# A change to a kernel

A Trainium2 kernel in raw Bass. Each change is traced through the code before it is run; then its result is given, and at the end why.

## The inputs

From the reference program:

~~~python
D_MODEL = 1024
BATCH = 1
SEQ = 512
DEPTH = 1
D_MIX = D_MODEL
D_REC = D_MIX // 2
D_ATT = D_MIX - D_REC
N_LRU_BLOCKS = 8
LRU_BLOCK = D_REC // N_LRU_BLOCKS
LRU_C = 8.0
CONV_WIDTH = 4
HEAD_DIM = 64
N_HEADS = D_ATT // HEAD_DIM
DILATED_PATTERNS = ((128, 1), (512, 4), (2048, 16))
ROPE_THETA = 10000.0
NORM_EPS = 1e-6
NEG_INF = -1e30
D_IN_PROJ = 2 * D_REC + 4 * D_ATT
SPLIT_IDX = (D_REC, 2 * D_REC, 2 * D_REC + D_ATT, 2 * D_REC + 2 * D_ATT, 2 * D_REC + 3 * D_ATT)
DEPTH_2 = 2
GRID_W = 64
CTX_LEN = 256
Q_BLOCK = 128
EPS = 1e-6
N_MOD = 6
A_HEADS = D_MODEL // 256
A_VDIM = 2 * HEAD_DIM
B_HEADS = D_MODEL // 128
B_KV_HEADS = B_HEADS // 4
B_GROUP = B_HEADS // B_KV_HEADS
A_Q = A_HEADS * 2 * HEAD_DIM
A_K = A_HEADS * 2 * HEAD_DIM
A_V = A_HEADS * A_VDIM
B_Q = B_HEADS * HEAD_DIM
B_K = B_KV_HEADS * HEAD_DIM
B_V = B_KV_HEADS * HEAD_DIM
EVEN_SPLITS = [A_Q, A_Q + A_K, A_Q + A_K + A_V, A_Q + A_K + A_V + B_Q, A_Q + A_K + A_V + B_Q + B_K]
MLA_NOPE = 64
def setup_inputs(seed=0):
    out = dict(first_inputs(seed))
    for name, value in second_inputs(seed + 1).items():
        if name != "x":
            out[name + "_2"] = value
    return out
def setup_inputs(seed=0):
    import zlib
    import numpy as np
    out = dict(_drawn_inputs(seed))
    spreads = {}
    factors = {'conv_b': 4.05,
     'b_rg_a': 8.0,
     'b_rg_x': 8.0,
     'b_ada_2': 4.578,
     'norm_mix_2': 3.808,
     'a_qk_norm_2': 6.244,
     'diff_lambda_2': 4.528,
     'a_subln_2': 2.972,
     'b_qk_norm_2': 8.0,
     'mla_q_norm_2': 8.0,
     'mla_kv_norm_2': 5.1,
     'mla_qk_norm_2': 8.0}
    for name, (base, spread) in spreads.items():
        noise = np.random.default_rng([zlib.crc32(name.encode()), seed]).standard_normal(out[name].shape)
        drawn = base * np.exp(spread * noise) if base else spread * noise
        out[name] = __import__('jax').numpy.asarray(drawn.astype(out[name].dtype))
    for name, factor in factors.items():
        out[name] = (out[name] * factor).astype(out[name].dtype)
    return out
~~~

## The kernel

This version passes the check below. Parts that the changes do not touch are left out, as marked.

~~~python
from contextlib import ExitStack
import numpy as np
import concourse.bass as bass
from concourse import mybir
ALU = mybir.AluOpType
ACT = mybir.ActivationFunctionType
F32 = mybir.dt.float32
FR = mybir.dt.float32r
I32 = mybir.dt.int32
U32 = mybir.dt.uint32
AX = mybir.AxisListType.X
D = 1024
# ... lines 13 to 86 left out
    def wait_ge(self, name, *key):
        if name == "read":
            b, v = self.c.bank[key]
            name = f"read{b}"
        elif name == "full":
            name = f"full{self.c.bank[key][0]}"
            v = self.c.value(name, key)
        else:
            v = self.c.value(name, key)
        if self.seen.get(name, 0) < v:
            self.e.wait_ge(self.c.sem(name), v)
            self.seen[name] = v
# ... lines 99 to 111 left out
def program(nc, T, out, known):
    ctx = ExitStack()
    with ctx:
        C = Counts(nc, ctx, known)
        v, s, g, pe, sp = nc.vector, nc.scalar, nc.gpsimd, nc.tensor, nc.sync
        V, S, G, P, Q = (Engine("V", v, C), Engine("S", s, C), Engine("G", g, C), Engine("P", pe, C),
                         Engine("Q", sp, C))
        K = Banks(P, C)
        arena = nc.sbuf_tensor("AR", [128, 207 * 256], F32)
        AR = arena.__enter__()
        arena.__exit__(None, None, None)
        ctx.enter_context(nc.sbuf_tensor("gap0", [128, 15280], F32))
        RQ = ctx.enter_context(nc.sbuf_tensor("RQ", [128, 512], FR))
        ctx.enter_context(nc.sbuf_tensor("gap2", [128, 336], F32))
        RK = []
        for j in range(6):
            ctx.enter_context(nc.sbuf_tensor(f"gapk{j}", [128, 512], F32))
            RK.append(ctx.enter_context(nc.sbuf_tensor(f"RK{j}", [128, 512], FR)))
# ... lines 130 to 144 left out
        GB = [AR[:, (24 + 4 * i) * 256:(28 + 4 * i) * 256] for i in range(4)] + [AR[:, 103 * 256:107 * 256]]
        MS = Region(40, 4)
        RB0, RB1 = (AR[:, (44 + 4 * i) * 256:(48 + 4 * i) * 256] for i in range(2))
        M = Region(52, 11)
        XN0, H0, F0 = 63 * 256, 87 * 256, 111 * 256
# ... lines 150 to 153 left out
        HT6 = AR[:, H0:H0 + 24 * 256].rearrange("p (c t) -> p c t", c=8)
        HT4 = AR[:, H0:H0 + 16 * 256].rearrange("p (c t) -> p c t", c=8)
# ... lines 156 to 168 left out
        rows, rowsc = AR[0:NROWS - 24, H0:H0 + 128], AR[0:24, H0 + 256:H0 + 384]
        WAX = AR[:, H0 + 4096:H0 + 5120].rearrange("p (a c n) -> p a c n", a=2, c=4)
        pos_i = AR[0:4, H0 + 5120:H0 + 5248].bitcast(I32)
        pos_f = AR[0:4, H0 + 5248:H0 + 5376]
        dlam = AR[:, H0 + 5376:H0 + 5632]
        COL = M.take(NROWS)
        brows = AR[0:48, H0 + 128:H0 + 256]
        prows = AR[0:6, F0 + 8192:F0 + 9216]
        sl = AR[:, H0 + 5632:H0 + 5888].rearrange("p (k m) -> p k m", m=32)
# ... lines 178 to 197 left out
        def add(key, src, shape, slot):
            LOAD_AT[key] = (slot, len(users[slot]), shape)
            users[slot].append(key)
            LOADS.append((key, src))
        def cyc(key, src, shape, slots):
            n = rr[tuple(slots)] = rr.get(tuple(slots), -1) + 1
# ... lines 204 to 210 stand in the diff
                for h in hs:
# ... lines 212 to 219 stand in the diff
                if (nm, l) == ("down", 0):
                    src = src.rearrange("(s p c) n -> p s (c n)", s=2, c=2)
                else:
                    src = src.rearrange("(p c) n -> p (c n)", c=4)
                cyc((nm, l, e, h), src, (4, 1024), ten if l else eight)
        def expert_loads(l):
            expert_load("gate", l, 0)
            for e in range(16):
                expert_load("up", l, e)
                if e < 15:
                    expert_load("gate", l, e + 1)
                expert_load("down", l, e)
        ada_loads(-1, [0, 1], two + [2, 3])
        for i in range(6):
            colchunk(("win", i), T["w_in"][0], i * 512, i * 512 + 512, two)
        ada_loads(-1, [2], two)
        ada_loads(0, [0, 1, 2], two)
        colchunk(("wout", 0), T["w_out"][0], 0, 512, [2])
# ... lines 238 to 247 stand in the diff
        add(("kvup",), T["w_kv_up_2"][0], (1, 2048), 0)
        add(("qup",), T["w_q_up_2"][0].rearrange("(c p) n -> p c n", p=128), (2, 1536), 1)
        ada_loads(1, [3], [6, 2], (0,))
        for i in range(2):
            colchunk(("outo", i), T["w_out_odd_2"][0], i * 512, i * 512 + 512, two)
        ada_loads(1, [3], [6, 2], (1,))
        ada_loads(1, [4], [3, 7])
        expert_loads(1)
        def weight(key):
            slot, _, (k, n) = LOAD_AT[key]
            return SLOT[slot][:, 0:k * n].rearrange("p (c n) -> p c n", c=k)
        def weight_wait(e, key):
            e.wait_ge(f"w{LOAD_AT[key][0]}", key)
        def slot_freed(e, slot, key):
            kind = key[0]
            if kind == "ada":
                e.wait_ge("full", "ada", key[1], key[2], key[3])
# ... lines 265 to 270 left out
            elif kind == "oute":
                e.wait_ge("full", "oute", key[1], 5)
# ... lines 273 to 304 left out
        ADA_NO = {a: i for i, a in enumerate(ADA)}
        BIAS_ROW = [a for a in ADA if a[1] in (2, 5)]
        BIAS_COL = [a for a in ADA if a[1] in (0, 1)]
        BIAS_PERM = [a for a in ADA if a[1] in (3, 4)]
        def ada_groups(l, j):
            if l < 0:
# ... lines 311 to 324 stand in the diff
            if (l, j) == (1, 5):
                Q.wait_ge("rb0", 1)
            if n:
                Q.wait_ge("read", "ada", *BIAS_ROW[n - 1], 1)
# ... lines 329 to 334 left out
        def pe_ada_mm(l, j, h, b, k0=0, k1=8):
            if k0 == 0:
                K.fill(b, "ada", l, j, h)
                weight_wait(P, ("ada", l, j, h))
                P.wait_ge("silu", "c" if l < 0 else "c2")
            w = weight(("ada", l, j, h))
            for k in range(k0, k1):
                c0 = 32 * (k % 4)
                m = pe.matmul(bank(b)[c0:c0 + 32, :], (sl if l < 0 else sl2)[:, k, :], w[:, k, :], start=(k < 4),
                              stop=(k >= 4), tile_position=(0, c0))
            if k1 == 8:
                m.then_inc(*K.full("ada", l, j, h))
        def pe_ada_end(l, j, b, b2=None):
            P.wait_ge("d2", "x")
            P.wait_ge("read", "ada", l, j, 0)
            P.wait_ge("read", "ada", l, j, 1)
            if j in (2, 5):
                for n, (gi, si, np_) in enumerate(ada_groups(l, j)):
                    for h in range(2):
                        b_ = K.fill(b2 if b2 and h else b, "adab", l, j, gi, h)
                        pe.matmul(bank(b_)[0:np_, :], sel[:, 128 * si:128 * si + np_], row_mem(l, j)[:, 512 * h:512 * h + 512],
                                  start=True, stop=True).then_inc(*K.full("adab", l, j, gi, h))
            else:
                for hf, b_ in enumerate((b, b2)):
                    K.fill(b_, "adat", l, j, hf)
                    for k in range(4 * hf, 4 * hf + 4):
                        m = pe.transpose(bank(b_)[:, 128 * (k % 4):128 * (k % 4) + 128],
                                         row_mem(l, j)[:, perm(k) if j > 2 else slice(128 * k, 128 * k + 128)], ident)
# ... lines 363 to 369 stand in the diff
            V.wait_ge("full", "ada", l, j, h)
            src, dst = bank(V.bank_of(("ada", l, j, h))), row_mem(l, j)[:, 512 * h:512 * h + 512]
            if j in (2, 5):
                V.wait_ge("bias", l, j)
                v.tensor_tensor(dst, RB0[:, 512 * h:512 * h + 512], src, ALU.add).then_inc(*V.read("ada", l, j, h))
            else:
                v.tensor_copy(dst, src).then_inc(*V.read("ada", l, j, h))
        def dve_ada_end(l, j):
            Mm = 1 if l < 0 else 2
            if j in (2, 5):
                for gi, si, np_ in ada_groups(l, j):
                    for h in range(2):
                        dst = GB[gi][0:np_, 512 * h:512 * h + 512]
                        V.wait_ge("full", "adab", l, j, gi, h)
                        src = bank(V.bank_of(("adab", l, j, gi, h)))[0:np_, :]
                        if l < 0:
                            V.wait_ge("d2", "x")
                            v.tensor_tensor(dst, src, dst, ALU.mult).then_inc(*V.read("adab", l, j, gi, h))
                        else:
                            v.tensor_copy(dst, src).then_inc(*V.read("adab", l, j, gi, h))
                return
            if (l, j) in ((0, 0), (0, 1)):
                V.wait_ge("read", "hT", "n1", 7, 0)
            if (l, j) in ((1, 0), (1, 1)):
                V.wait_ge("read", "hT", "ne", 7, 0)
                V.wait_ge("read", "hT", "nc", 7, 0)
            if (l, j) in ((1, 3), (1, 4)):
                V.wait_ge("x0T", 15)
            V.wait_ge("read", "bcol")
            V.wait_ge("read", "pcol")
            bcol_ = PCOL[:, :, BIAS_PERM.index((l, j))] if j > 2 else BCOL[:, BIAS_COL.index((l, j)), :]
            for hf in range(2):
                V.wait_ge("full", "adat", l, j, hf)
                v.tensor_reduce(MC[j][:, 4 * hf:4 * hf + 4, 0:Mm],
                                bank(V.bank_of(("adat", l, j, hf))).rearrange("p (k g m) -> p k m g", k=4, g=4)[:, :, 0:Mm, :],
                                AX, ALU.add).then_inc(*V.read("adat", l, j, hf))
            for hf in range(2):
                V.wait_ge("read", "adat", l, j, hf)
            v.tensor_tensor(MC[j][:, :, 0:Mm], MC[j][:, :, 0:Mm], bcol_.unsqueeze(2).broadcast_to([128, 8, Mm]), ALU.add)\
                .then_inc(*V.up("mcol", l, j))
            if j in (1, 4):
                gcol = PCOL[:, :, 4 + l] if j == 4 else col("norm_pre", 0, 8) if l < 0 else col("norm_mix_2", 8 * l, 8)
                V.wait_ge("mcol", l, j)
                for m_ in range(Mm):
                    v.scalar_tensor_tensor(MG[j][:, :, m_], MC[j][:, :, m_], 1.0, gcol, ALU.add, ALU.mult)\
                        .then_inc(*V.up("mod", l, j, m_))
        def pe_ada(l, j, b):
            pe_ada_mm(l, j, 0, b)
            pe_ada_mm(l, j, 1, 13 - b)
            pe_ada_end(l, j, b, 13 - b)
        def dve_ada(l, j):
            dve_ada_row(l, j, 0)
            dve_ada_row(l, j, 1)
            dve_ada_end(l, j)
        NORM = {"n1": (X, XN6, 4, 0, -1, (0, 1)), "nc": (CX, XN6[:, 4:6, :], 2, 4, 0, (0, 1)),
                "ne": (X, XN6, 4, 0, 0, (0, 1)), "m0": (XALL, XN6, 6, 0, 0, (3, 4)),
                "no": (XALL, XN6, 6, 0, 1, (0, 1)), "m1": (XALL, XN6, 4, 0, 1, (3, 4))}
        HTP = {"n1": [(0, 4, 0)], "nc": [(4, 2, 1)], "ne": [(0, 4, 0)], "m0": [(0, 4, 0), (4, 2, 1)],
# ... lines 428 to 431 left out
        def act_norm(tag):
            src, xn, nt = NORM[tag][0:3]
            for j in range(nt):
                junk = xn[:, j, :]
                if tag in ("m0", "m1"):
                    junk = AR[:, H0 + 5120:H0 + 6144]
                    S.wait_ge("res", MLAST[NORM[tag][4]], OUTP[MLAST[NORM[tag][4]]] + j)
                    if j:
                        S.wait_ge("sq", tag, j - 1)
                if tag == "no":
                    S.wait_ge(f"xr{j}", 0)
                if tag == "n1":
                    S.wait_ge(f"dx{j}", 0)
                s.activation(junk, src[:, j, :], ACT.Square, accum_out=SSQ[tag][:, j:j + 1])\
# ... lines 446 to 453 stand in the diff
        def dve_norm(tag, behind_first=None):
            src, xn, nt = NORM[tag][0:3]
            V.wait_ge("sq", tag, nt - 1)
            dve_rstd_a(tag, SSQ[tag], 1.0 / D)
            dve_rstd_b(tag)
            V.wait_ge("rs", tag)
            for j in range(0, nt, 2):
                v.tensor_scalar(xn[:, j, :], src[:, j, :], RS[tag][1][:, j:j + 1], None, ALU.mult)\
                    .then_inc(*V.up("xn_v", tag, j))
                if j == 0 and behind_first:
                    behind_first()
# ... lines 465 to 475 left out
        def pe_hT(tag, behind=None, chunks=(0, 8)):
            n = chunks[0] * len(HTP[tag])
            xn_wait(P, tag)
            for c in range(*chunks):
                for pi, (j0, nj, m_) in enumerate(HTP[tag]):
                    b = K.fill(((4, 5, 2, 3) if tag in ("m0", "m1") else (4, 5, 6, 7))[n % 4], "hT", tag, c, pi)
                    n += 1
                    for j in range(nj):
                        m = pe.transpose(bank(b)[:, 128 * j:128 * j + 128],
                                         XN6[:, j0 + j, perm(c) if tag in ("m0", "m1") else
# ... lines 486 to 495 left out
        def dve_hT(tag):
# ... lines 497 to 499 left out
            for c in range(8):
                for pi, (j0, nj, m_) in enumerate(HTP[tag]):
# ... lines 502 to 507 left out
        def act_hT(tag):
# ... lines 509 to 511 left out
            for c in range(8):
                for pi, (j0, nj, m_) in enumerate(HTP[tag]):
# ... lines 514 to 521 left out
        class Attn:
            def __init__(self, tag, units, Pb, Pt, masked=False, fill=(), fills=None, Rb=None):
                self.tag, self.units, self.Pb, self.Pt, self.masked = tag, units, Pb, Pt, masked
                self.Rb = Rb
                self.mx, self.den, self.rd = st(16), st(8), st(8)
                self.mixed = bool(units[-1].get("mix"))
                n = len(units)
                rest, self.fill = list(fill), []
                for i in range(n):
                    k = -(-len(rest) // (n - i))
                    self.fill.append(rest[:k])
                    rest = rest[k:]
                if fills is not None:
                    self.fill = [fills.get(i, []) for i in range(n)]
                for i, u in enumerate(units):
                    r_ = u.get("row")
                    if r_ is not None:
                        uses = qp_use[r_]
                        u["cell"] = QP[r_][len(uses) % 2]
                        n_ = 256 * r_ + 128 * (len(uses) % 2)
                        u["cellr"] = RQ[:, n_:n_ + 128]
                        u["cell_before"] = uses[-2] if len(uses) >= 2 else None
                        uses.append((tag, i))
        def pool_attn(A):
            for i, u in enumerate(A.units):
# ... lines 547 to 552 left out
        def pe_scores(A, i):
# ... lines 554 to 563 left out
            if u.get("khl"):
                at = 0
                for n0, n1, *parts in u["khl"]:
                    for n_, kk_ in enumerate(parts):
# ... lines 568 to 589 left out
        def pe_attn(A, fill=None):
            n = len(A.units)
            for step in range(n + 4):
                if step < n:
                    pe_scores(A, step)
                i = step - 2
                if 0 <= i < n and not A.units[i].get("skip"):
                    pe_turn_p(A, i)
                i = step - 3
                if 0 <= i < n and not A.units[i].get("skip"):
                    u = A.units[i]
                    nn = u["nk"] // 128
                    b = K.fill(6 + (i // 2 if A.mixed else i) % 2, "pv", A.tag, i)
                    P.wait_ge("read", "tr", A.tag, i)
                    u["vready"](P)
                    ptc = A.Pt[i % len(A.Pt)]
                    for k in range(nn):
                        m = pe.matmul(bank(b)[:, 0:128], ptc[:, 128 * k:128 * k + 128], u["v"](k), start=(k == 0),
                                      stop=(k == nn - 1))
                    m.then_inc(*K.full("pv", A.tag, i))
                i = step - 4
                if 0 <= i < n:
                    for it in A.fill[i]:
                        fill(it)
        def act_exp(A, i):
# ... lines 615 to 622 left out
            if i >= 8:
                S.wait_ge("rd", A.tag, i - 8 + (i % 2 == 0 and A.Rb is not None))
# ... lines 625 to 628 left out
        def act_attn(A, fill=None):
            n = len(A.units)
            for step in range(n + 4):
                i = step - 1
                if A.mixed and 0 <= i < n and A.units[i].get("mix"):
                    pc = A.Pb[i % len(A.Pb)]
                    S.wait_ge("mixr", A.tag, i)
                    S.wait_ge("read", "sc", A.tag, i)
                    s.activation(pc[:, 0:A.units[i]["nk"]], pc[:, 0:A.units[i]["nk"]], ACT.Copy,
                                 scale=A.rd[:, i % 8:i % 8 + 1]).then_inc(*S.up("mixs", A.tag, i))
                if step < n:
                    act_exp(A, step)
                i = step - 2
                if 0 <= i < n and i % 2 == 0 and not A.units[i].get("skip"):
                    nk = A.units[i]["nk"]
                    if i >= len(A.Pt):
                        S.wait_ge("full", "pv", A.tag, i - len(A.Pt))
                    S.wait_ge("full", "tr", A.tag, i)
                    s.copy(A.Pt[i % len(A.Pt)][:, 0:nk], psf[:, 2048:2048 + nk]).then_inc(*S.read("tr", A.tag, i))
                i = step - 4
                if 0 <= i < n:
                    for it in A.fill[i]:
                        fill(it)
        def dve_max(A, i):
            u = A.units[i]
            nk, p0 = u["nk"], 2 * (i % 2)
            nm = A.mx[:, i % 8:i % 8 + 1]
# ... lines 656 to 659 left out
            if A.masked:
# ... lines 661 to 666 left out
                v.tensor_scalar(nm, nm, -1.0, None, ALU.mult).then_inc(*V.up("mx", A.tag, i))
            else:
                v.tensor_reduce(nm, sc_, AX, ALU.max, negate=True).then_inc(*V.up("mx", A.tag, i))
# ... lines 670 to 677 left out
        def dve_attn(A, fill=None):
            n = len(A.units)
            for step in range(n + 4):
# ... lines 681 to 695 left out
                if 0 <= i < n and i % 2 and not A.units[i].get("skip"):
                    nk = A.units[i]["nk"]
                    k = i - (len(A.Pt) if not A.mixed else 2 * len(A.Pt))
                    if not A.mixed and i >= len(A.Pt):
                        V.wait_ge("full", "pv", A.tag, i - len(A.Pt))
                    if A.mixed and i >= 2:
                        V.wait_ge("full", "pv", A.tag, i - 2)
# ... lines 703 to 706 left out
                if 0 <= i < n and not A.units[i].get("skip"):
                    u = A.units[i]
                    b, vo, dv = V.bank_of(("pv", A.tag, i)), u.get("vo", 0), u["dv"]
                    V.wait_ge("full", "pv", A.tag, i)
                    if A.mixed:
                        v.tensor_copy(u["out"], bank(b)[:, vo:vo + dv]).then_inc(*V.read("pv", A.tag, i))
                    else:
                        V.wait_ge("rd", A.tag, i)
                        v.tensor_scalar(u["out"], bank(b)[:, vo:vo + dv], A.rd[:, i % 8:i % 8 + 1], None, ALU.mult)\
                            .then_inc(*V.read("pv", A.tag, i))
# ... lines 717 to 720 left out
        def pool_pairs(A, fill=None):
# ... lines 722 to 750 left out
        def pe_pairs(A, fill=None):
            n = len(A.units)
            for step in range(n + 4):
# ... lines 754 to 765 left out
                if i % 2 and 0 <= i < n:
# ... lines 767 to 777 left out
                    m.then_inc(*K.full("pv", A.tag, i))
        def pt_free(e, A, i):
            k = i - len(A.Pt)
            if k >= 0:
                e.wait_ge("read" if k % 2 else "full", "pv", A.tag, k + 1 - k % 2)
        def act_pairs(A, fill=None):
# ... lines 784 to 797 left out
        def dve_pairs(A, fill=None):
            n = len(A.units)
            for step in range(n + 4):
# ... lines 801 to 822 left out
                if i % 2 and 0 <= i < n:
# ... lines 824 to 826 left out
                    V.wait_ge("full", "pv", A.tag, i)
                    v.tensor_tensor(A.units[i]["out"], bank(b)[:, 0:128], A.Pt[i % len(A.Pt)][:, nk:nk + 128], ALU.mult)\
                        .then_inc(*V.read("pv", A.tag, i))
        OUTP = {"oute": 6, "outo": 4}
        def ot_parts(key):
            return [(c, j0, nj) for c in range(4) for (j0, nj) in ((0, 4), (4, 2))] if key == "oute" else []
        def pe_outproj(key, O, OT):
            nts = OUTP[key]
            for k, (c, j0, nj) in enumerate(ot_parts(key)):
# ... lines 836 to 838 left out
                m.then_inc(*K.full("ot", key, k))
            n = 0
            k = len(ot_parts(key))
            if k:
                P.wait_ge("read", "ot", key, k - 1)
                P.wait_ge("read", "ot", key, k - 2)
# ... lines 845 to 854 left out
        def act_outproj(key, OT, scale_blk):
            for k, (c, j0, nj) in enumerate(ot_parts(key)):
                if k % 2 == 0:
                    S.wait_ge("full", "ot", key, k)
                    src = bank(S.bank_of(("ot", key, k)))[:, 0:128 * nj]
                    dst = OT[:, c, 128 * j0:128 * (j0 + nj)]
                    if scale_blk is not None and c < 4:
                        s.activation(dst, src, ACT.Copy, scale=scale_blk).then_inc(*S.read("ot", key, k))
                    else:
                        s.copy(dst, src).then_inc(*S.read("ot", key, k))
        def dve_outproj(key, OT, scale_blk, tmps, l):
            nts = OUTP[key]
            for k, (c, j0, nj) in enumerate(ot_parts(key)):
                if k % 2:
                    V.wait_ge("full", "ot", key, k)
                    src = bank(V.bank_of(("ot", key, k)))[:, 0:128 * nj]
                    dst = OT[:, c, 128 * j0:128 * (j0 + nj)]
                    if scale_blk is not None and c < 4:
                        v.tensor_scalar(dst, src, scale_blk, None, ALU.mult).then_inc(*V.read("ot", key, k))
                    else:
                        v.tensor_copy(dst, src).then_inc(*V.read("ot", key, k))
# ... lines 876 to 918 left out
        def sp_loads_late():
            sp.dma_start(mask, T["k_mask"]).then_inc(*Q.up("d1", "x", by=16))
            Q.wait_ge("wax0", 0)
            for a, nm in enumerate(("w_rg_a", "w_rg_x")):
                for b in range(2):
                    sp.dma_start(WAX[64 * b:64 * b + 64, a, :, 64 * b:64 * b + 64],
                                 T[nm][0].rearrange("(c b) i j -> b i c j", b=2)[b]).then_inc(*Q.up("d1", "x", by=16))
# ... lines 926 to 936 left out
        def sp_loads():
# ... lines 938 to 947 left out
            sp.dma_start(GB[0], T["norm_post"][0].partition_broadcast(128)).then_inc(*Q.up("d2", "x", by=16))
# ... lines 949 to 1065 left out
        def act_win_cols(n, dst):
            S.wait_ge("full", "ada", -1, 1, 1)
# ... lines 1068 to 1120 left out
        def act_lru(c, stage):
# ... lines 1122 to 1129 left out
            if stage == 1:
                S.wait_ge("gate", c, 0)
# ... lines 1132 to 1145 left out
        def dve_lru(c, stage):
            if stage == 0:
                for a, dst in enumerate((A2, A3)):
                    V.wait_ge("read", "lru", c, a)
                    v.tensor_scalar(dst, dst, 0.5, 0.5, ALU.mult, ALU.add).then_inc(*V.up("gate", c, a))
            if stage == 1:
                V.wait_ge("gate", c, 1)
# ... lines 1153 to 1252 left out
        def pool_wr(l):
            if l == 0:
                G.wait_ge("full", "sc", "eb", 46)
# ... lines 1256 to 1273 left out
        units = []
# ... lines 1275 to 1281 left out
        def fine(l, j):
            return [("ada", l, j, h, k) for h in range(2) for k in (0, 2, 4, 6)] + [("none",), ("ada_end", l, j)]
        fills = [("lru", i) for i in range(5)] + fine(-1, 2) + [("silu_gb", j) for j in range(4)]
# ... lines 1285 to 1291 left out
        def pe_fill1(it):
            if it == ("lru", 0):
                pe_lru(3)
            if it[0] == "ada":
                _, l, j, h, k = it
                pe_ada_mm(l, j, h, (1, 3)[h], k, k + 2)
            if it[0] == "ada_end":
                pe_ada_end(it[1], it[2], 1, 3)
            if it[0] == "ya_sq":
                K.fill(3, "yasq")
                P.wait_ge("ones", 0)
                P.wait_ge("yasq", 3)
                for j in range(4):
                    for c in range(4):
                        m = pe.matmul(bank(3)[:, 2 * j:2 * j + 2], xa[:, c, 128 * j:128 * j + 128], ones,
                                      start=(c == 0), stop=(c == 3))
                m.then_inc(*K.full("yasq"))
# ... lines 1309 to 1320 left out
        def dve_fill1(it):
            if it[0] == "lru":
                dve_lru(3, it[1])
            if it[0] == "ada" and it[4] == 6:
                dve_ada_row(it[1], it[2], it[3])
            if it[0] == "ada_end":
                dve_ada_end(it[1], it[2])
            if it[0] == "silu_gb":
                j = it[1]
                V.wait_ge("sgb_t", j)
                v.scalar_tensor_tensor(gb[:, j, :], YT[j % 2], 1.0, gb[:, j, :], ALU.add, ALU.mult)\
                    .then_inc(*V.up("sgb", j))
            if it[0] == "ya_sq":
                V.wait_ge("full", "yasq")
                v.tensor_copy(ssa, bank(3)[:, 0:8].rearrange("p (j a) -> p j a", a=2)[:, :, 0])\
                    .then_inc(*V.read("yasq"))
                V.wait_ge("read", "yasq")
                dve_rstd_a("ya", ssa, 1.0 / 512)
                dve_rstd_b("ya")
        mixb = AR[:, F0 + 6144:F0 + 10240].rearrange("p (j d) -> p j d", j=4)
        def dve_yb():
            V.wait_ge("sgb", 3)
            for i in (30, 31):
                V.wait_ge("read", "pv", "a1", i)
# ... lines 1345 to 1474 left out
        for ij in [(i, j) for i in (0, 1) for j in range(4)] + [(i, j) for i in (2, 3, 4) for j in range(6)]:
# ... lines 1476 to 1478 left out
            if ij[0] != 2:
                EVEN.append(("hn", *ij))
                behind.append(ij)
# ... lines 1482 to 1484 left out
        for k, (i, j) in enumerate(HNS):
# ... lines 1486 to 1589 left out
        Pb4 = [AR[:, H0 + 768 * i:H0 + 768 * i + 768] for i in range(4)]
        PTb = [AR[:, H0 + 3072 + 768 * i:H0 + 3840 + 768 * i] for i in range(2)]
        RbA = [AR[:, H0 + 4096 + 128 * i:H0 + 4224 + 128 * i] for i in range(2)]
        OT = AR[:, F0:F0 + 6144].rearrange("p (c t) -> p c t", c=8)
        units = []
        for j in range(6):
            k0, nk = (0, 768) if j < 4 else (512, 256)
            for h in range(4):
                for c in range(2):
                    units.append(dict(q=QK[64 * c:64 * c + 64, h, 128 * j:128 * j + 128], k=QK[:, 4 + h, k0:k0 + nk],
# ... lines 1600 to 1604 left out
        def khl(kv, p, r):
            return [(n0, n1, a[64 * r:64 * r + 64, :], QK[64 * r:64 * r + 64, 12 if kv == r else 13, n0:n1])
                    for (n0, a), n1 in zip(KHL[kv][p], (512, 768))]
        def act_khl(i):
            kv, r = i // 2, i % 2
            S.wait_ge("read", "hturn", *HTS[-1])
            S.wait_ge("read", "hturn", *HTS[-2])
            for n, (n0, n1, a, src) in enumerate(khl(kv, 0, r)):
                s.copy(a, src).then_inc(*S.up("kh", kv, r, n))
        def dve_khl(i):
            kv, r = i // 2, i % 2
# ... lines 1616 to 1622 stand in the diff
            for h in range(8):
                r = h % 2
                def kready(e):
                    QK_ready(e)
                    e.wait_ge("kl", 1, 1, 1)
                hl = [(0, 512, *(KHL[h // 4][p][0][1] for p in range(2))),
                      (0, 256, *(KHL[h // 4][p][1][1] for p in range(2)))]
                units.append(dict(q=QK[64 * r:64 * r + 64, 8 + h // 2, 128 * j:128 * j + 128],
# ... lines 1631 to 1643 stand in the diff
                S.wait_ge("read", "pv", "ea", 45)
                S.wait_ge("read", "pv", "ea", 47)
                if j:
                    S.wait_ge("sub", j - 1)
                s.activation(sq, O6[:, j, 0:512], ACT.Square).then_inc(*S.up("subsq", j))
            if it[0] == "rstd":
                act_rstd("sub")
        def dve_fillB(it):
            if it[0] == "sq":
                j = it[1]
                V.wait_ge("subsq", j)
                v.tensor_reduce(ssA[:, 4 * j:4 * j + 4], sq.rearrange("p (h f) -> p h f", f=128), AX, ALU.add)\
                    .then_inc(*V.up("sub", j))
            if it[0] == "rstd":
# ... lines 1658 to 1663 stand in the diff
                V.wait_ge("rs", "sub")
                v.tensor_tensor(o3, o3, RS["sub"][1][:, 4 * j:4 * j + 4].unsqueeze(2).broadcast_to([128, 4, 128]),
                                ALU.mult).then_inc(*V.up("subo", j))
        def dve_gsc():
            v.tensor_scalar(gsc, col("a_subln_2"), 1.0 - LAM0, None, ALU.mult).then_inc(*V.up("gsc", 0))
        tmps = [AR[:, H0 + 512 * i:H0 + 512 * i + 512] for i in range(2)]
        def pe_oute():
            P.wait_ge("subo", 5)
            P.wait_ge("read", "pv", "eb", 47)
            pe_outproj("oute", O6, OT)
        norm_mem("m0")
        MLAST = {0: "oute", 1: "outo"}
        XDRAM = {0: T["x_rows"], 1: out.rearrange("a t d -> (a t) d")}
        lt, tk = AR[:, H0 + 768:H0 + 1536], AR[0:48, H0:H0 + 512]
        vals, idxu = AR[0:48, H0 + 512:H0 + 576], AR[0:48, H0 + 576:H0 + 640].bitcast(U32)
        idxf = AR[0:48, H0 + 640:H0 + 704]
# ... lines 1680 to 1686 left out
        def pe_route(l):
            parts = HTP[f"m{l}"]
            def route(half):
                P.wait_ge("wr", l)
                hT_wait(P, f"m{l}", 4 * half + 3)
                for pi, (n0, n1) in enumerate(((0, 512), (512, 768))[0:len(parts)]):
# ... lines 1693 to 1795 left out
        def moe_order():
            o = [("turn_x", 0, 0), ("gate", 0, 0), ("gate", 0, 1), ("turn_x", 1, 0)]
# ... lines 1798 to 1879 left out
        def act_experts0():
            for kind, e, h in moe_order():
# ... lines 1882 to 1888 left out
                if kind == "turn_a":
                    if e >= 2:
                        S.wait_ge("used", ("down", 0, e - 2, 1))
# ... lines 1892 to 1897 left out
        def dve_experts0():
            yo = moe_mem(0)[1]
            mod_wait(V, "m0")
# ... lines 1901 to 1904 left out
            for kind, e, h in moe_order():
# ... lines 1906 to 1938 left out
                if kind == "down" and h == 1:
# ... lines 1940 to 1942 left out
                    for q_ in range(2):
                        p_ = slice(64 * q_, 64 * q_ + 64)
                        t = v.scalar_tensor_tensor(yo[e % 2][0:64, 512 * q_:512 * q_ + 512], bank(4)[p_, :], GT[p_, e:e + 1],
                                                   GB[3][p_, 512 * q_:512 * q_ + 512], ALU.mult, ALU.mult)
                    t.then_inc(*V.read("down0", e))
                    for q_ in range(4):
                        p_, n_ = slice(32 * q_, 32 * q_ + 32), slice(256 * q_, 256 * q_ + 256)
                        t = v.scalar_tensor_tensor(yo[e % 2][64:96, n_], bank(5)[p_, 0:256], GTC[p_, e:e + 1],
                                                   GB[4][p_, n_], ALU.mult, ALU.mult)
                    t.then_inc(*V.read("downc", e))
        xF1 = [RB0[:, 512 * i:512 * i + 512].rearrange("p (k c) -> p k c", c=64) for i in range(2)]
        aF1 = [RB1[:, 512 * i:512 * i + 512].rearrange("p (k c) -> p k c", c=128) for i in range(2)]
        ac1 = [mask, QPX]
        def pe_experts1():
            xs, _ = moe_mem(1)
            nb_ = 0
            for kind, e, h in moe_order():
# ... lines 1960 to 1973 left out
                else:
                    b = {"gate": 0, "up": 2, "down": 4}[kind] + e % 2
                    if h == 0:
                        K.fill(b, kind + "1", e)
                    if kind == "down":
# ... lines 1979 to 1981 left out
                    last = (kind, e, h) == ("down", 15, 1)
# ... lines 1983 to 1987 left out
                    for c in range(4):
                        if last and c == 2:
                            weight_wait(P, (kind, 1, e, h))
                        op = aF1[e % 2][:, c, 64 * h:64 * h + 64] if kind == "down" else xF1[e % 2][:, 4 * h + c, :]
# ... lines 1992 to 1996 left out
        def act_experts1():
            for kind, e, h in moe_order():
                if kind == "gate" and h == 1:
# ... lines 2000 to 2004 left out
                if kind == "turn_a":
                    if e >= 2:
                        S.wait_ge("used", ("down", 1, e - 2, 1))
# ... lines 2008 to 2010 left out
        def dve_experts1():
# ... lines 2012 to 2015 left out
            for kind, e, h in moe_order():
# ... lines 2017 to 2025 left out
                if kind == "gate" and h == 1:
# ... lines 2027 to 2034 left out
                if kind == "down" and h == 1:
# ... lines 2036 to 2039 left out
                    for q_ in range(2):
                        p_ = slice(64 * q_, 64 * q_ + 64)
                        t = v.scalar_tensor_tensor(yo[e % 2][:, 512 * q_:512 * q_ + 512], bank(b)[p_, :], GT[p_, e:e + 1],
                                                   GB[3][p_, 512 * q_:512 * q_ + 512], ALU.mult, ALU.mult)
# ... lines 2044 to 2073 left out
        def act_moe(l):
# ... lines 2075 to 2078 left out
            act_norm(tag)
            act_hT(tag)
            act_aff(l)
            s.preload_act_table_set("exp_and_others")
# ... lines 2083 to 2113 stand in the diff
        def sp_moe(l):
            nts = dims(l)[0]
            xn_wait(Q, f"m{l}")
            sp.dma_start(T["h_rows"][0:128 * nts, :].rearrange("(j p) d -> p j d", p=128), XN6[:, 0:nts, :])\
# ... lines 2118 to 2123 left out
        cqT = AR[:, F0:F0 + 1024].rearrange("p (c t) -> p c t", c=2)
        ckT = AR[:, F0 + 1024:F0 + 1792]
        krn = AR[:, F0 + 1792:F0 + 1984].rearrange("p (j f) -> p j f", j=6)
        TM = AR[:, F0 + 1984:F0 + 2496].rearrange("p (s j c f) -> p s j c f", s=2, j=4, c=2)
        GRP = []
        for i in range(2):
            o_ = F0 + 2496 + 6656 * i
            GRP.append((AR[0:96, o_:o_ + 2048].rearrange("p (h t) -> p h t", h=4),
# ... lines 2132 to 2143 left out
        def dve_tables_odd():
# ... lines 2145 to 2148 left out
            V.wait_ge("full", "ada", 1, 1, 0)
# ... lines 2150 to 2158 left out
        def pe_odd():
# ... lines 2160 to 2162 left out
            pe_ada_mm(1, 2, 0, 7)
            pe_ada_mm(1, 2, 1, 6)
            for j in range(6):
# ... lines 2166 to 2171 left out
                if j == 1:
                    pe_ada_end(1, 2, 7)
# ... lines 2174 to 2179 left out
            for i, (j0, nj) in enumerate(((0, 4), (4, 2))):
# ... lines 2181 to 2203 left out
        def dve_odd():
# ... lines 2205 to 2215 left out
            dve_ada_row(1, 2, 0)
            dve_ada_row(1, 2, 1)
            taken(0)
            taken(1)
            dve_ada_end(1, 2)
# ... lines 2221 to 2240 left out
            for i, (j0, nj) in enumerate(((0, 4), (4, 2))):
# ... lines 2242 to 2244 left out
            for i, (j0, j1) in enumerate(((0, 4), (4, 6))):
# ... lines 2246 to 2279 left out
        def grp_free(e, gi):
            if gi >= 2:
                e.wait_ge("full", "pv", "o", 16 * (gi - 2) + 15)
# ... lines 2283 to 2420 left out
        units, fills = [], {}
        for gi in range(4):
# ... lines 2423 to 2427 left out
            for hp in range(2):
                for j in range(4):
                    for hh in (2 * hp, 2 * hp + 1):
                        units.append(dict(q=qTg[:, hh, 128 * j:128 * j + 128], k=kTg[:, hh, :], nk=768, ready=ready,
                                          vready=vready, v=lambda k, hh=hh, Vg=Vg: Vg[:, k, 64 * hh:64 * hh + 64],
                                          out=OT4[:, 2 * gi + hp, 128 * j:128 * j + 128]))
            if gi < 3:
                for i in range(STEPS[gi + 1]):
                    fills.setdefault(max(0, 16 * gi - 2 + i), []).append(("up", gi + 1, i))
        ATO = Attn("o", units, Pb4, [RB0, RB1, GB[3]], fills=fills, Rb=RbA)
        norm_mem("m1")
        def tensor():
            pe_colc()
            pe_ada_mm(-1, 0, 0, 0)
            pe_bcols()
            pe_ada_mm(-1, 0, 1, 1)
            pe_ada_end(-1, 0, 6, 7)
            pe_ada_mm(-1, 1, 0, 2)
            pe_cols()
            pe_hT("n1", chunks=(0, 4))
            pe_ada_mm(-1, 1, 1, 3)
            pe_ada_end(-1, 1, 0, 1)
# ... lines 2450 to 2454 left out
            pe_attn(AT1, pe_fill1)
            pe_mixa(0)
            pe_mixa(1)
            pe_ybT()
# ... lines 2459 to 2465 stand in the diff
            pe_ada(1, 0, 7)
            pe_ada(1, 1, 6)
            pe_hT("no")
# ... lines 2469 to 2472 left out
            P.wait_ge("read", "pv", "o", 63)
            pe_outproj("outo", None, OT4)
            pe_moe(1)
        def vector():
# ... lines 2477 to 2479 left out
            dve_norm("n1")
            dve_ada_row(-1, 1, 0)
            dve_cols()
            dve_ada_row(-1, 1, 1)
            dve_ada_end(-1, 1)
# ... lines 2485 to 2494 left out
            dve_attn(AT1, dve_fill1)
            dve_yb()
            dve_norm("nc")
            dve_wout()
            dve_hT("nc")
            dve_x1()
            dve_norm("ne")
            dve_tables()
# ... lines 2503 to 2509 stand in the diff
            V.wait_ge("gsc", 0)
            dve_outproj("oute", OT, gsc, tmps, 0)
            dve_moe(0)
            dve_ada(1, 0)
            dve_ada(1, 1)
            dve_norm("no")
# ... lines 2516 to 2523 left out
        def scalar():
# ... lines 2525 to 2536 left out
            act_attn(AT1, act_fill1)
# ... lines 2538 to 2543 left out
            s.preload_act_table_set("natural_log_exp_and_others")
            act_grid()
            S.wait_ge("x1", 3)
# ... lines 2547 to 2553 stand in the diff
            act_outproj("oute", OT, gsc)
            act_moe(0)
            s.preload_act_table_set("natural_log_exp_and_others")
# ... lines 2557 to 2565 left out
        def gpsimd():
# ... lines 2567 to 2571 left out
            pool_attn(ATA)
            pool_pairs(ATB, lambda it: None)
            pool_outproj("oute", tmps)
# ... lines 2575 to 2579 left out
            G.wait_ge("read", "pv", "o", 63)
# ... lines 2581 to 2584 left out
        def sync():
            for i, (key, src) in enumerate(LOADS):
                slot, no, (k, n) = LOAD_AT[key]
# ... lines 2588 to 2590 left out
                    sp_loads()
                if i == 3:
                    sp_loads_rows()
                if i == 6:
# ... lines 2595 to 2601 stand in the diff
                if key == ("ada", 1, 2, 0):
                    Q.wait_ge("scat", 0, 15)
# ... lines 2604 to 2614 stand in the diff
                if slot == 6 and key[1] == 0:
                    Q.wait_ge("xw", 0)
                if key == ("ada", 1, 3, 0):
                    xn_wait(Q, "no")
                if key == ("ada", 1, 3, 1):
                    Q.wait_ge("full", "pv", "o", 47)
                    Q.wait_ge("upk", 3, 5)
                    Q.wait_ge("upU", 3, 9)
                if key == ("ada", 1, 4, 1):
                    Q.wait_ge("full", "pv", "o", 63)
                if slot == 11 and not no:
                    Q.wait_ge("full", "route", 1, 0)
                if slot == 9 and key[1] == 0:
                    Q.wait_ge("xw", 0)
                if key == ("down", 1, 0, 0):
                    Q.wait_ge("xw", 1)
                if slot == 10 and not no:
                    idx_wait(Q, 1)
                if no:
                    slot_freed(Q, slot, users[slot][no - 1])
                dst = SLOT[slot][:, 0:k * n]
                if key == ("down", 1, 15, 1):
                    sp.dma_start(dst[:, 0:2048], src[:, 0:2048]).then_inc(*Q.up("wlast", 0, by=16))
                    dst, src = dst[:, 2048:4096], src[:, 2048:4096]
                sp.dma_start(dst if len(src.shape) == 2 else dst.rearrange("p (c n) -> p c n", c=k), src).then_inc(*Q.up(f"w{slot}", key, by=16))
# ... lines 2640 to 2672 left out
~~~

## The check

Each version is built for the chip and then run in the instruction-level simulator with its race detector on. The run must end, and the outputs must be finite and agree with the reference within bounds. A version can fail by a data race, a semaphore race, a deadlock, NaN or inf, wrong values, a read of memory that it has not written, or a refusal by the build. The simulator fills memory that was never written with NaN and refuses most reads of bytes that still belong to an earlier tile. The race detector takes semaphore waits and drains, with what follows from them, as order. Queue order serves between TensorE's matmuls and transposes, except in the row-tile case below; on another engine it does not order a compute instruction's write after an earlier compute instruction's read, whatever the distance. It also counts as data races, when nothing orders them, two engines on one PSUM bank and 32-partition quadrant, reads included; two matmuls from different row tiles of one tiling mode into one bank and quadrant; and two Pool instructions in which different Q7 cores both read or both write the same 16 partitions, the cores being counted from each operand's start partition. A wait on an engine's compute instruction covers its earlier compute instructions. Most reads of SBUF or PSUM bytes last written under another tensor's name are refused, padding included.

## Change 1, to the kernel above

~~~diff
--- before.py
+++ after.py
@@ -204,7 +204,7 @@
             add(key, src, shape, slots[n % len(slots)])
         def colchunk(key, w, n0, n1, slots):
             cyc(key, w[:, n0:n1].rearrange("(c p) n -> p c n", p=128), (w.shape[0] // 128, n1 - n0), slots)
-        two, eight, ten = [0, 1], [0, 1, 2, 3, 6, 9, 4, 5], [4, 5, 0, 1, 3, 11, 9, 6, 2, 10]
+        two, eight, ten = [0, 1], [4, 5, 0, 1, 2, 3, 6, 9], [4, 5, 0, 1, 3, 11, 9, 6, 2, 10]
         def ada_loads(l, js, slots, hs=(0, 1)):
             w = T["w_ada"][0] if l < 0 else T["w_ada_2"][l]
             for j in js:
@@ -212,8 +212,6 @@
                     colchunk(("ada", l, j, h), w, j * 1024 + h * 512, j * 1024 + h * 512 + 512, slots)
         def expert_load(nm, l, e):
             for h in range(2):
-                if (nm, l, e, h) == ("up", 0, 0, 1):
-                    ada_loads(0, [5], [4, 5])
                 if (nm, l, e, h) == ("gate", 1, 1, 0):
                     ada_loads(1, [5], [6, 2])
                 src = T[f"w_exp_{nm}_2"][l, e, h * 512:h * 512 + 512, :]
@@ -238,10 +236,9 @@
         colchunk(("wout", 1), T["w_out"][0], 512, 1024, two)
         for i, (a, b) in enumerate(EVEN_CH):
             colchunk(("even", i), T["w_in_even_2"][0], a, b, two)
+        ada_loads(0, [3, 4, 5], two)
         for i in range(2):
             colchunk(("oute", i), T["w_out_even_2"][0], i * 512, i * 512 + 512, two)
-        ada_loads(0, [3], [8, 7])
-        ada_loads(0, [4], [4, 5])
         expert_loads(0)
         ada_loads(1, [0, 1, 2], [0, 1, 2, 3, 4, 5])
         colchunk(("odd",), T["w_in_odd_2"][0], 0, 416, two)
@@ -311,14 +308,16 @@
                 return [(0, 0, 128)]
             if j == 2:
                 return [(1, 0, 128), (2, 1, 128)] if l == 0 else [(2, 0, 128)]
-            return [(3, 0, 128), (4, 1, 128)] if l == 0 else [(3, 0, 128)]
+            return [(4, 1, 128), (3, 0, 128)] if l == 0 else [(3, 0, 128)]
         def ada_row_used(e, l, j):
             if j in (2, 5):
                 e.wait_ge("full", "adab", l, j, ada_groups(l, j)[-1][0], 1)
             else:
                 e.wait_ge("full", "adat", l, j, 1)
         def row_mem(l, j):
-            return AR[:, H0:H0 + 1024] if j == 4 else RB1
+            if (l, j) == (0, 5):
+                return GB[3]
+            return AR[:, H0:H0 + 1024] if (l, j) == (1, 4) else RB1
         def sp_bias(l, j):
             n = BIAS_ROW.index((l, j))
             Mm = 1 if l < 0 else 2
@@ -363,7 +362,7 @@
                     m.then_inc(*K.full("adat", l, j, hf))
         def dve_ada_row(l, j, h):
             n = ADA_NO[(l, j)]
-            if j == 4:
+            if (l, j) == (1, 4):
                 res_wait(V, MLAST[l])
             elif n:
                 ada_row_used(V, *ADA[n - 1])
@@ -446,8 +445,6 @@
                     .then_inc(*S.up("sq", tag, j))
             act_rstd(tag)
             S.wait_ge("rs", tag)
-            if tag == "m0":
-                S.wait_ge("full", "ada", 0, 3, 0)
             for j in range(1, nt, 2):
                 s.activation(xn[:, j, :], src[:, j, :], ACT.Copy, scale=RS[tag][1][:, j:j + 1])\
                     .then_inc(*S.up("xn_a", tag, j))
@@ -1616,7 +1613,21 @@
             for n, ((n0, n1, a, src), hi) in enumerate(zip(khl(kv, 1, r), khl(kv, 0, r))):
                 V.wait_ge("kh", kv, r, n)
                 v.tensor_tensor(a, src, hi[2].bitcast(F32), ALU.subtract).then_inc(*V.up("kl", kv, r, n))
-        ATA = Attn("ea", units, Pb4, PTb, fills={8 + 8 * i: [i] for i in range(4)})
+        fills = {8 + 8 * i: [("khl", i)] for i in range(4)}
+        for i, it in enumerate(fine(0, 3) + fine(0, 4)):
+            fills.setdefault(30 + i * 9 // 10, []).append(it)
+        ATA = Attn("ea", units, Pb4, PTb, fills=fills)
+        def pe_fillA(it):
+            if it[0] in ("ada", "ada_end"):
+                pe_fill1(it)
+        def act_fillA(it):
+            if it[0] == "khl":
+                act_khl(it[1])
+        def dve_fillA(it):
+            if it[0] == "khl":
+                dve_khl(it[1])
+            else:
+                dve_fill1(it)
         units = []
         for j in range(6):
             k0, nk = (0, 768) if j < 4 else (512, 256)
@@ -1631,13 +1642,16 @@
                                   khl=hl if j < 4 else hl[1:], row=r, nk=nk, ready=kready, vready=VV_ready,
                                   v=lambda k, h=h, k0=k0: VV[:, k0 // 128 + k, 512 + 64 * (h // 4):576 + 64 * (h // 4)],
                                   out=OT[:, 4 + h // 2, 128 * j:128 * j + 128]))
-        ATB = Attn("eb", units, Pb4, [AR[:, H0 + 3072:H0 + 4096], GB[0], GB[3]], Rb=RbA,
-                   fill=[("sq", j) for j in range(6)] + [("rstd",)] + [("mul", j) for j in range(6)])
+        fillsB = [("sq", j) for j in range(6)] + [("rstd",)] + [("mul", j) for j in range(6)]
+        fillsB += [("ada", 0, 5, h, k) for h in range(2) for k in (0, 2, 4, 6)]
+        ATB = Attn("eb", units, Pb4, [AR[:, H0 + 3072:H0 + 4096], GB[0], AR[:, F0 + 14592:F0 + 15616]],
+                   Rb=RbA, fills={i: [it] for i, it in enumerate(fillsB)})
         ssA, gsc = st(24), st(1)
         rstd_mem("sub", 24)
         sq = AR[:, H0 + 4608:H0 + 5120]
         def pe_fillB(it):
-            pass
+            if it[0] == "ada":
+                pe_ada_mm(0, 5, it[3], 7, it[4], it[4] + 2)
         def act_fillB(it):
             if it[0] == "sq":
                 j = it[1]
@@ -1658,6 +1672,8 @@
                 V.wait_ge("sub", 5)
                 dve_rstd_a("sub", ssA, 1.0 / 128)
                 dve_rstd_b("sub")
+            if it[0] == "ada" and it[4] == 6:
+                dve_ada_row(0, 5, it[3])
             if it[0] == "mul":
                 j = it[1]
                 o3 = O6[:, j, 0:512].rearrange("p (h f) -> p h f", f=128)
@@ -2083,31 +2099,37 @@
             act_experts1() if l else act_experts0()
         def dve_moe(l):
             tag = f"m{l}"
-            for h in range(2):
-                dve_ada_row(l, 3, h)
             def fourth():
                 for h in range(2):
                     dve_ada_row(l, 4, h)
-            dve_norm(tag, fourth)
-            dve_ada_end(l, 3)
-            dve_ada_end(l, 4)
+            if l:
+                for h in range(2):
+                    dve_ada_row(l, 3, h)
+                dve_norm(tag, fourth)
+                dve_ada_end(l, 3)
+                dve_ada_end(l, 4)
+            else:
+                dve_norm(tag)
             dve_hT(tag)
             dve_topk(l)
             dve_idx(l)
-            dve_ada_row(l, 5, 0)
-            dve_ada_row(l, 5, 1)
+            if l:
+                dve_ada_row(l, 5, 0)
+                dve_ada_row(l, 5, 1)
             dve_ada_end(l, 5)
             dve_experts1() if l else dve_experts0()
         def pe_moe(l):
-            for j, b0 in ((3, 6), (4, 4)):
-                for h in range(2):
-                    pe_ada_mm(l, j, h, b0 + h)
-            pe_ada_end(l, 3, 6, 7)
-            pe_ada_end(l, 4, 0, 1)
+            if l:
+                for j, b0 in ((3, 6), (4, 4)):
+                    for h in range(2):
+                        pe_ada_mm(l, j, h, b0 + h)
+                pe_ada_end(l, 3, 6, 7)
+                pe_ada_end(l, 4, 0, 1)
             pe_route(l)
             pe_topk(l)
-            for h in range(2):
-                pe_ada_mm(l, 5, h, 4 + h)
+            if l:
+                for h in range(2):
+                    pe_ada_mm(l, 5, h, 4 + h)
             pe_idx(l)
             pe_ada_end(l, 5, 4, 5)
             pe_experts1() if l else pe_experts0()
@@ -2459,7 +2481,7 @@
             pe_wout()
             pe_hT("nc")
             pe_even()
-            pe_attn(ATA, lambda i: None)
+            pe_attn(ATA, pe_fillA)
             pe_pairs(ATB, pe_fillB)
             pe_oute()
             pe_moe(0)
@@ -2503,7 +2525,7 @@
             dve_even()
             V.wait_ge("full", "even", 4, 5)
             V.wait_ge("full", "hturn", *HTS[-1])
-            dve_attn(ATA, dve_khl)
+            dve_attn(ATA, dve_fillA)
             V.wait_ge("full", "pv", "ea", 47)
             dve_pairs(ATB, dve_fillB)
             dve_gsc()
@@ -2547,7 +2569,7 @@
             act_norm("ne")
             act_even()
             S.wait_ge("full", "even", 4, 5)
-            act_attn(ATA, act_khl)
+            act_attn(ATA, act_fillA)
             S.wait_ge("full", "pv", "ea", 47)
             act_pairs(ATB, act_fillB)
             S.wait_ge("gsc", 0)
@@ -2595,7 +2617,7 @@
                     sp_loads_late()
                 if key[0] == "ada" and key[3] == 1 and key[2] in (2, 5):
                     sp_bias(key[1], key[2])
-                if key == ("up", 0, 0, 1):
+                if key == ("down", 0, 0, 0):
                     sp_moe(0)
                 if key == ("gate", 1, 1, 1):
                     sp_moe(1)
@@ -2604,11 +2626,9 @@
                     for j in range(6):
                         sp.dma_start(XALL[:, j, :], T["x_rows"][128 * j:128 * j + 128, :])\
                             .then_inc(*Q.up(f"xr{j}", 0, by=16))
-                if key[0:3] in (("ada", 0, 3), ("ada", 0, 4)):
-                    Q.wait_ge("full", "pv", "eb", 47)
-                if slot == 8:
-                    Q.wait_ge("full", "ot", "oute", len(ot_parts("oute")) - 1)
-                if key[0:2] in (("gate", 0), ("up", 0)):
+                if key[0:3] == ("gate", 0, 0):
+                    Q.wait_ge("read", "pv", "eb", 47)
+                if key[0:3] == ("gate", 0, 1):
                     Q.wait_ge("full", "oute", 1, 5)
                 if key == ("wout", 0):
                     Q.wait_ge("full", "yasq")
~~~

### Trace

1. Hunks in order.
   - `eight` is rotated to `[4, 5, 0, 1, 2, 3, 6, 9]`.
   - The nested `ada_loads(0, [5], [4, 5])` goes. `ada_loads(0, [3, 4, 5], two)` enters before `oute`, and slots 8/7 and 4/5 lose their layer-0 ada loads.
   - Layer-0 `ada_groups` for j=5 becomes `[(4,1),(3,0)]`.
   - `row_mem` gives GB[3] for (0,5) and RB1 for (0,3) and (0,4). `dve_ada_row` keeps `res_wait` only for (1,4).
   - `act_norm` loses the m0 wait on `full ada 0 3 0`.
   - ATA gets `khl` and `ada` fills in banks 1 and 3.
   - ATB gets (0,5) fills in bank 7, and its third Pt moves to F0+14592.
   - `dve_moe` and `pe_moe` drop layer-0 row work, except `ada_end(0,5)`.
   - `sync` moves `sp_moe(0)` and changes the slot waits.

2. Slots by hand.
   - gate0→4,5; up0→0,1; gate1→2,3; down0→6,9; up1→4,5.
   - The last four pairs of the 96 loads are gate15→4,5, down14→0,1, up15→2,3, down15→6,9.
   - Reuse distance stays four pairs, and `slot_freed(Q, slot, users[slot][no - 1])` follows the key.
   - Slots 6 and 9 now first take down0. `key[1] == 0` still matches, so `xw 0` is waited.
   - `sp_moe(0)` runs at `("down",0,0,0)`, before that wait.
   - The queue ahead of it needs only `read pv eb 47` and `full oute`, neither of which depends on experts. No cycle appears.

3. Do slots 0–5 overwrite live attention data?
   - Gate0 waits `read pv eb 47`. V posts that after waiting `full pv eb 47`, so it covers PE and V readers.
   - up0 in slots 0 and 1 follows the `oute` weights through `e.wait_ge("full", "oute", key[1], 5)`.
   - gate1 in slots 2 and 3 waits `full oute 1 5`. Later loads sit behind it on the issuing queue, so dropping the repeated wait changes nothing.
   - The bases in SLOT are left out. The guards match the old regions' guards, or are stronger for 4 and 5, except that slot 0 now waits only for `full oute 0 5`.

4. Shared load slots 0 and 1.
   - Six ada chunks, then two `oute`, an even addition, so parity is kept.
   - (0,4) waits `full ada 0 3`, (0,5) waits `full ada 0 4`, and `oute` waits `full ada 0 5`. PE reaches these in ATA, ATA, ATB and then `pe_oute`, the same order.
   - `sp_bias(0,5)` waits `read ada 0 2 1` before refilling RB0. Queue order has also waited for (0,4)'s half in late ATA.

5. ATA fill timing.
   - There are 48 units and 20 items at `30 + i * 9 // 10`: 30, 30, 31, …, 38 for (0,3), then 39, 39, 40, …, 47. Index 32 also holds `khl 3`. All fit.
   - PE runs item i at step i+4, so the first bank-1 matmul comes after scores 34.
   - Units 32–47 have j≥4 and nk=256, so their scores need one bank, 0 or 2 by `p0 = 2 * (i % 2)`. Units 30 and 31 were the last 768-wide ones.
   - Bank 0 for unit 32 could be refilled only after unit 30 was read, and bank 2 for unit 33 only after 31. Banks 1 and 3 are therefore idle by step 34.

6. Can ATA stall?
   - Item 7 (h=1, k=6) sits at 36 and `ada_end` at 38.
   - At step 42 PE waits `read ada 0 3 1`. V gives it at its unit-36 fill, which needs PE work of about step 40 at most. That was already issued.
   - The last `ada_end` is at 47, with its final half at 45: the same spacing. `("none",)` falls through `dve_fill1`.

7. Bank 1 across the ATA/ATB edge.
   - The transposes of (0,4) fill banks 1 and 3, and V reduces them. ATB unit 0 then has 768 columns, which reach bank 1.
   - Does PE wait for `read adat 0 4 0`? The bank wait of `pe_scores`/`pe_pairs` is in lines left out. If the fill covers only p0, this would race; if it takes both banks, it is ordered. This stays open.

8. Bank 7 in ATB.
   - Items 13–16 hold h=0 over four units, and 17–20 hold h=1; the second `K.fill(7)` waits V's row at item 16.
   - An interleaved pv fill of bank 7 would stop PE with the group unfinished. The bank of `pe_pairs` pv is in lines left out.
   - Item indices 0–12 equal the former one-per-unit distribution, so `sq`, `rstd` and `mul` do not move.

9. Accumulation. `start=(k < 4)` with `tile_position=(0, c0)` puts each pair k, k+4 in its own quadrant. The Trainium skill's PSUM page says the first-matmul clear covers the bank in the written quadrants only, so four open groups in one bank survive being split over steps.

10. Third Pt at F0+14592..15616.
    - QK has 14 rows of 768 (10752) and VV 6×640 (3840); together 14592. The offset matches the end of both if they are packed from F0. Their declarations are left out.
    - The top, 15616, is 172·256, inside AR.
    - Pt is written before it is read, as in the other buffers. V's last read, of `[:, nk:nk+128]`, is covered by `read pv eb 47` before slots 4 and 5 load.

11. GB[3] as both row and destination.
    - PE issues (4,0), (4,1), (3,0), (3,1), all reading `row_mem` = GB[3].
    - V writes GB[4] first. It writes GB[3] columns 0–511 only after `full adab 0 5 3 0`, and both readers of those columns, (4,0) and (3,0), are then complete. Columns 512–1023 wait for (3,1).
    - The old order would have overwritten the row early; the swap closes it. `ada_groups(l, j)[-1][0]` is now 3, still the last issued.
    - GB[4] is H0+4096..5120, overlapping RbA and `sq`, but it is written after `dve_idx` as before.

12. RB1 reuse. Row (0,4) waits `full adat 0 3 1` through `ada_row_used`; row (0,5) waits (0,4). `mcol`/`mod` producers for (0,3) and (0,4) come earlier than `dve_hT("m0")`, so those waits are met.

13. Removed waits.
    - `full ada 0 3 0` in `act_norm` protected XN from the slot-8 weights, which are no longer loaded.
    - XN writes for m0 still follow `res`, which follows `oute` and so the `ot` transposes. `res_wait` guarded H0..H0+1024, which layer 0 no longer uses as a row.
    - Slot 7's first user becomes (1,4,1), guarded by `full pv o 63`.

14. After experts0, slots 6 and 9 hold down15 instead of up15. Norm `no` waits `xr`, loaded in a queue that waits `scat 0 15`, which follows down15's results. XN reuse is closed.

15. Forecast. Nothing printed fails. The riskiest access that the printed lines settle is GB[3] overwritten in place, closed by `V.wait_ge("full", "adab", l, j, gi, h)` with the reversed groups. The remaining risk is the bank-1/3 handover into ATB and the pv bank of the pairs. A pass is the likelier forecast; a data race comes second.

Verdict before the run: it passes the check (chance of passing: 66 in 100).

### Result

The version passed the check. It also gave the right result on a Trainium2 chip.

## Why change 1 passed

A near version failed with a data race:

~~~text
RaceCondition: Single-core race (core 0)
WRITE(AR) without proper synchronization with prior op READ(AR) which is DVE instruction #1129, but this WRITE is only synchronized with DVE instructions through #1128. The current op is SDMA packets on HWDGE queue of SP (qSPDynamicHW) engines 0,1,2,3,4,5,6,7,8,9,10,11,12,13,14,15 (#76 on engine 0).
Prior Instruction I-11321 : DVE TensorTensor wait:S[s_full6]>=80 out=[dt.float32@AR_set+34432:[[52992, 128], [1, 128]]] in=[dt.float32@PS_set+3072:[[4096, 128], [1, 128]], dt.float32@AR_set+43264:[[52992, 128], [1, 128]]] op=AluOpType.mult  update:S[s_read6]++1
[cut]
~~~

From that version to this one:

~~~diff
--- before.py
+++ after.py
@@ -241,5 +241,5 @@
             colchunk(("oute", i), T["w_out_even_2"][0], i * 512, i * 512 + 512, two)
         expert_loads(0)
-        ada_loads(1, [0, 1, 2], [4, 5, 0, 1, 2, 3])
+        ada_loads(1, [0, 1, 2], [0, 1, 2, 3, 4, 5])
         colchunk(("odd",), T["w_in_odd_2"][0], 0, 416, two)
         add(("kvup",), T["w_kv_up_2"][0], (1, 2048), 0)
@@ -2628,5 +2628,5 @@
                             .then_inc(*Q.up(f"xr{j}", 0, by=16))
                 if key[0:3] == ("gate", 0, 0):
-                    Q.wait_ge("full", "pv", "eb", 47)
+                    Q.wait_ge("read", "pv", "eb", 47)
                 if key[0:3] == ("gate", 0, 1):
                     Q.wait_ge("full", "oute", 1, 5)
~~~

The change moves ATB's third Pt buffer to `AR[:, F0 + 14592:F0 + 15616]`, and gate 0 is now the first expert load into slots 4 and 5. The line that keeps this right is `Q.wait_ge("read", "pv", "eb", 47)`.

PE's full count is too early, because V still reads Pt afterwards in `v.tensor_tensor(A.units[i]["out"], bank(b)[:, 0:128], A.Pt[i % len(A.Pt)][:, nk:nk + 128], ALU.mult)`.

The near version waited on `"full"`, and its message fits unit 47 exactly. F0 is 28416, so Pt starts at 43008. With nk 256 the read is at 43264, the printed AR input. 47 % 3 = 2 picks this buffer. The output 34432 is F0 + 7·768 + 640, that is OT row 7, j = 5.

The DMA was ordered with DVE through #1128, while this read is #1129. The message gives no destination, and SLOT's bases are left out, but the writer is a gate-0 load by elimination. Every later load sits behind a wait on `full oute`, which PE posts after `P.wait_ge("read", "pv", "eb", 47)`, and every earlier load is the same in the version that passed. The other differing line, the slot order in `ada_loads(1, [0, 1, 2], ...)`, concerns such later loads and plays no part in this race. The `"read"` increment sits on that multiply itself, so waiting for it orders the write after the read. The rule comes from the check: a write needs a wait or an explicit drain, or what follows from them, that covers another engine's earlier read.

The GB[3] in-place hazard is closed by the reversed groups and the `adab` waits.

The trace in hindsight. Step 3 decided it: `read pv eb 47` covers "PE and V readers", and step 10 ties that to V's last read of Pt. Step 15 ranked GB[3] as riskiest; the near run shows that the Pt handover also depended on one wait.

Step 10 is false at "The top, 15616, is 172·256": 15616 is 61·256, and F0 + 15616 = 44032 is 172·256.

The result settles step 7's bank-1 handover in the simulator. For step 8, the near message puts unit 47's pv at PSUM 3072, which is 6·512, so bank 6 and not bank 7.

Steps 3, 10 and 13 rested partly on left-out slot bases or declarations, and steps 7 and 8 on left-out bank waits.

To carry over. When a weight load is moved onto a region that an attention buffer used, find that buffer's last reader on any engine. Make the load wait on that reader's own increment or on one that covers it, since the matmul's full count does not cover a later Vector read.
